# A change to a kernel

A Trainium2 kernel in raw Bass. Each change is traced through the code before it is run; then its result is given, and at the end why.

## The inputs

From the reference program:

~~~python
D_MODEL = 2048
BATCH = 1
SEQ = 256
DEPTH = 2
DEC_BATCH = 1
DEC_SEQ = 64
PAST_LEN = 128
CHUNK = 64
N_META = 16
ROPE_THETA = 10000.0
EPS = 1e-6
Q_BLOCK = 128
N_AB = (DEPTH + 1) // 2
N_CD = DEPTH // 2
A_HEADS = 8
A_KV_HEADS = 2
A_HEAD_DIM = D_MODEL // 2 // A_HEADS
IDX_HEADS = 16
IDX_DIM = 64
TOPK_MAX = 256
B_HEADS = 8
B_Q_RANK = D_MODEL // 4
B_KV_RANK = D_MODEL // 8
B_NOPE = 128
B_ROPE = 64
B_V = D_MODEL // 2 // B_HEADS
C_WIDTH = D_MODEL // 2
C_BLOCKS = 8
C_BLOCK = C_WIDTH // C_BLOCKS
CONV_W = 4
RG_C = 8.0
D_HEADS = 4
D_KDIM = D_MODEL // 2 // D_HEADS
D_VDIM = 256
D_FF = 4 * D_MODEL
AB_SPLITS = [A_HEADS * A_HEAD_DIM, A_KV_HEADS * A_HEAD_DIM, A_KV_HEADS * A_HEAD_DIM,
             IDX_HEADS * IDX_DIM, IDX_DIM, IDX_HEADS, B_Q_RANK, B_KV_RANK, B_ROPE]
AB_IN = sum(AB_SPLITS)
AB_OUT = A_HEADS * A_HEAD_DIM + B_HEADS * B_V
CD_SPLITS = [C_WIDTH, C_WIDTH, D_HEADS * D_KDIM, D_HEADS * D_KDIM, D_HEADS * D_VDIM, D_HEADS * D_VDIM]
~~~

The reference program's inputs, by name, type and shape:

~~~text
x_prompt: float32 [1, 256, 2048]
x_sample: float32 [1, 64, 2048]
cache_a_k: float32 [1, 1, 128, 2, 128]
cache_a_v: float32 [1, 1, 128, 2, 128]
cache_a_kidx: float32 [1, 1, 128, 64]
cache_b_latent: float32 [1, 1, 128, 256]
cache_b_krope: float32 [1, 1, 128, 64]
state_c_conv: float32 [1, 1, 3, 1024]
state_c_h: float32 [1, 1, 1024]
state_d_s: float32 [1, 1, 4, 256, 256]
meta_tokens: float32 [16, 2048]
norm_mix: float32 [2, 2048]
norm_mlp: float32 [2, 2048]
ab_w_in: float32 [1, 2048, 3472]
ab_w_out: float32 [1, 2048, 2048]
a_q_norm: float32 [1, 128]
a_k_norm: float32 [1, 128]
b_q_lat_norm: float32 [1, 512]
b_w_uq: float32 [1, 512, 1536]
b_kv_lat_norm: float32 [1, 256]
b_w_ukv: float32 [1, 256, 2048]
b_qn_norm: float32 [1, 128]
b_qr_norm: float32 [1, 64]
b_kn_norm: float32 [1, 128]
b_kr_norm: float32 [1, 64]
cd_w_in: float32 [1, 2048, 6144]
cd_w_out: float32 [1, 2048, 2048]
c_conv_w: float32 [1, 4, 1024]
c_conv_b: float32 [1, 1024]
c_gate_a_w: float32 [1, 8, 128, 128]
c_gate_a_b: float32 [1, 1024]
c_gate_x_w: float32 [1, 8, 128, 128]
c_gate_x_b: float32 [1, 1024]
c_lambda: float32 [1, 1024]
d_out_norm: float32 [1, 256]
mlp_w_up: float32 [2, 2048, 8192]
mlp_w_down: float32 [2, 8192, 2048]
~~~

## The kernel

This version passes the check below. Parts that the changes do not touch are left out, as marked.

~~~python
from contextlib import ExitStack
import numpy as np
import concourse.bass as bass
from concourse import mybir
F32 = mybir.dt.float32
F32R = mybir.dt.float32r
ACT = mybir.ActivationFunctionType
ALU = mybir.AluOpType
P = 128
D = 2048
KT = D // P
NS_TOK, NMETA, SEQ = 64, 16, 256
TP = NMETA + SEQ
T = NS_TOK + TP
PAST = 128
KEYS = PAST + T
CHUNK = 64
EPS = 1e-6
UNIT = 1024
CU = 8
NR = 4
U_ABIN, N_ABIN = 0, 7
U_UQ = U_ABIN + CU * N_ABIN
U_KN = U_UQ + 6
U_V = U_KN + 2
U_ABOUT = U_V + 2
U_MLP0 = U_ABOUT + 4 * CU
U_CDIN, N_CDIN = U_MLP0 + 32 * CU, 12
GATE_CHUNKS, GATE_AT = (2, 3, 4, 5), 6
U_CDOUT = U_CDIN + N_CDIN * CU + len(GATE_CHUNKS)
U_MLP1 = U_CDOUT + 4 * CU
N_UNITS = U_MLP1 + 32 * CU
G_ABIN = 0
G_ABOUT = G_ABIN + N_ABIN
G_MLP0 = G_ABOUT + 4
G_CDIN = G_MLP0 + 32
G_CDOUT = G_CDIN + N_CDIN
G_MLP1 = G_CDOUT + 4
G_END = G_MLP1 + 32
KA, KK, WI, QI, CKV, VA, CQ, QA = 0, 2, 3, 4, 12, 14, 16, 20
CX, CG, DK, DQ, DV, DG = 0, 8, 16, 24, 32, 40
def cd_chunk(c):
    return U_CDIN + CU * c + sum(g < c for g in GATE_CHUNKS), CU + (c in GATE_CHUNKS)
QT = [(0, 0, 208), (80, 128, 336), (208, 128, 464)]
SEG = [0, 208, 416, 752]
QN = [(0, 80), (80, 208), (208, 336)]
KTILE = [(0, 128), (128, 208), (208, 336), (336, 464)]
TT = [(0, 80), (80, 208), (208, 336)]
SAMPLE = slice(NMETA, NMETA + NS_TOK)
I0, O0 = (NMETA, 80, 208), (0, 320, 576)
NPT = 704
TOPK_S, TOPK_P = (PAST + NS_TOK) // 4, SEQ // 4
NEG, TAKEN = -1e30, -3e38
GAIN = {}
# ... lines 55 to 61 left out
NGAIN = _n
GAMMA = [1.0 - 2.0 ** (-5.0 - h) for h in range(4)]
def at(i, per, c):
    if i is None:
        return c
    return i * per + c
class Chain:
    def __init__(self, eng, sem):
        self.eng, self.sem, self.n = eng, sem, 0
    def mark(self, ins):
        ins.then_inc(self.sem, 1)
        self.n += 1
        return self.n
    def need(self, n):
        self.eng.wait_ge(self.sem, n)
    def link(self, ins):
        self.need(self.mark(ins))
def build(nc, x_in, wstream, gains_in, cst_in, tabs_in, adm_in, ret_in, decq_in,
# ... lines 80 to 82 left out
    with ctx:
        def sem(name):
            return ctx.enter_context(nc.semaphore(name))
        base, end = 16512, 229344
        cur = [base]
        def keep(name, shape, dt=F32):
            t = nc.alloc_sbuf_tensor_at(name, shape, dt, offset=cur[0])
            cur[0] += int(np.prod(shape[1:])) * 4
            cur[0] = (cur[0] + 31) // 32 * 32
            return t
        def place(name, shape, offset, dt=F32):
            size = int(np.prod(shape[1:])) * 4
            assert offset % 32 == 0 and offset + size <= end, (name, offset, size, end)
            return nc.alloc_sbuf_tensor_at(name, shape, dt, offset=offset)
        TB = T * 4
# ... lines 98 to 115 left out
        ident, ones = cst[:, 0, :], cst[:, 1, :]
        decq = place("decq", [P, 4, NS_TOK], tab_at + 2 * TB)
        A = cur[0]
# ... lines 119 to 127 left out
        sdq = place("sdq", [P, T], A + 14 * TB)
        sqq = place("sqq", [P, 12, T], A + 20 * TB)
        rbq = place("rbq", [P, 4, T], A + 24 * TB)
        sdk = place("sdk", [P, KEYS], A + 28 * TB)
        B = A + 2 * KT * TB
# ... lines 133 to 136 left out
        C = B + 28 * TB
# ... lines 138 to 142 left out
        W = C3 + 2 * KEYS * 4
        sqk = place("sqk", [P, 2, 4, KEYS], W)
        acc = place("acc", [P, SEG[3]], W)
        rt = place("rt", [P, 2, SEG[3]], W + SEG[3] * 4)
        sq4 = place("sq4", [P, 4, T], W + SEG[3] * 4)
        rb4 = place("rb4", [P, 4, T], W + 3 * SEG[3] * 4)
        sqm = place("sqm", [P, 4, T], W + 3 * SEG[3] * 4)
        sdr = place("sdr", [P, T], W + 3 * SEG[3] * 4 + 4 * TB)
        pr = place("pr", [P, 3, SEG[3]], W)
        pta = place("pta", [P, 2, 4, P], W + 9 * 1024)
        ptb = place("ptb", [P, 2, 3, P], W + 9 * 1024 + 4096)
        V = W + 9 * 1024 + 4096 + 3072
        kA = place("kA", [P, 2, KEYS], V)
        kk = place("kk", [P, KEYS], V + 2 * KEYS * 4)
        vA = place("vA", [P, 4, 256], V + 3 * KEYS * 4)
        biasA = place("biasA", [P, SEG[3]], V + 3 * KEYS * 4 + 4096)
        sdm = place("sdm", [P, 2, T], V + 3 * KEYS * 4 + 4096 + SEG[3] * 4)
        vB = place("vB", [P, 4, 1024], V)
        pairrow = place("pairrow", [P, 4, P], V + 16384)
        hh = place("hh", [P, 16, T], B, F32R)
        hl = place("hl", [P, 16, T], B + 16 * TB, F32R)
        mt1 = place("mt1", [P, 4, T], B + 32 * TB)
        mt2 = place("mt2", [P, 4, T], B + 36 * TB)
        ssq = place("ssq", [P, 4, T], W)
        sst = place("sst", [P, 4, T], W + 4 * TB)
        z2 = place("z2", [P, 48, T], B)
        xs = place("xs", [P, KT, NS_TOK], B + DG * TB)
        t1 = place("t1", [P, 8, T], B + DG * TB)
# ... lines 171 to 192 left out
        PS = ctx.enter_context(nc.psum_tensor("PS", [P, 8, 512], F32))
        def gcol(name, i=0, rows=slice(0, P)):
            c = GAIN[name] + i
            return gains[rows, c:c + 1]
# ... lines 197 to 207 left out
        pad_zero = sem("pad_zero")
# ... lines 209 to 216 left out
        k_sq, k_ms, k_psum, k_sd, k_rinv, k_turned = (sem("k_sq"), sem("k_ms"), sem("k_psum"), sem("k_sd"),
                                                      sem("k_rinv"), sem("k_turned"))
        qi_turned = sem("qi_turned")
        qa_sq, qa_ms, qa_sd, qa_rinv, qa_bc, qa_turned = (
            sem("qa_sq"), sem("qa_ms"), sem("qa_sd"), sem("qa_rinv"), sem("qa_bc"), sem("qa_turned"))
        qb_sq, qb_ms, qb_sd, qb_rinv, qb_bc, qb_turned = (
            sem("qb_sq"), sem("qb_ms"), sem("qb_sd"), sem("qb_rinv"), sem("qb_bc"), sem("qb_turned"))
        kn_raw, kn_sq, kn_ms, kn_sd, kn_rinv, kn_bc, kn_turned = (
            sem("kn_raw"), sem("kn_sq"), sem("kn_ms"), sem("kn_sd"), sem("kn_rinv"), sem("kn_bc"), sem("kn_turned"))
        kpad_ready, pair_ready = sem("kpad_ready"), sem("pair_ready")
# ... lines 227 to 257 left out
        def halves(k):
            cs = (ALL, LIVE)[k // 2]
            t0 = (DK, DQ)[k // 2] + 4 * (k % 2)
            v = z2[:, t0:t0 + 4, :].rearrange("p (h e) t -> p h e t", e=2)
            cosb, sinb = (tab[:, i, cs].unsqueeze(1).to_broadcast([P, 2, cs.stop - cs.start]) for i in range(2))
            return v[:, :, 0, cs], v[:, :, 1, cs], cosb, sinb, rr[:, :, :, cs]
        X_FINAL = [0, G_MLP0, G_CDIN, G_MLP1]
        NORM_G = [G_ABIN, G_MLP0, G_CDIN, G_MLP1]
        X_PIECES = [(t, t + 1) for t in range(4)] + [(t, t + 2) for t in range(4, KT, 2)]
        ALL, LIVE = slice(0, T), slice(NMETA, T)
        COLS = [ALL, ALL, ALL, LIVE]
        MOVES = ((slice(0, NS_TOK), SAMPLE), (slice(NS_TOK, NS_TOK + NMETA), slice(0, NMETA)),
                 (slice(NMETA + NS_TOK, T),) * 2)
        CD_COLS = [ALL, ALL, LIVE, LIVE, ALL, ALL, LIVE, LIVE, ALL, ALL, LIVE, LIVE]
        def SB(n):
            return 4 * (1 - NORM_G[n] % 2) + 3
        IDX_AT = [(3, 4), (3, 5), (3, 6)] + [(4, k) for k in range(1, 6)]
        @block.sync
        def _(sp):
            def x_piece(i):
                a, b = X_PIECES[i]
                sp.dma_start(x[:, a:b], x_in[:, a:b]).then_inc(x_in_s[i], 16)
# ... lines 280 to 304 left out
        def _(act):
            def split(u, i=None, per=0):
                s = u % NR
                act.wait_ge(stage_full[s], at(i, 16 * per // NR, 16 * (u // NR + 1)))
                if u >= NR:
                    act.wait_ge(unit_done, at(i, per, u - NR + 1))
                act.activation(w_hi[:, s, :], stage[:, s, :], ACT.Copy).then_inc(hi_ready, 1)
            def step(u0, i=None, per=0, last=False, hook=None, each=None):
                for k in range(NR, CU + (0 if last else NR)):
                    split(u0 + k, i, per)
                    if hook and k == NR + 5:
                        hook()
                    if each:
                        each(k)
            def norm_tiles(n, t0, t1):
                for t in range(t0, t1):
                    for src, dst in MOVES if n == 2 else ((COLS[n],) * 2,):
                        e = act.activation(xh[:, t, dst], x[:, t, src], ACT.Copy, scale=gcol("norm", 16 * n + t))
                    e.then_inc(xh_ready, 1)
            def norm_ahead(n):
                def f(k):
                    if k == NR:
                        act.wait_ge(evac, X_FINAL[n] - 1)
                    if k < NR + 6:
                        norm_tiles(n, 2 * (k - NR), 2 * (k - NR) + 2)
                return f
            def norm_rest(n):
                act.wait_ge(evac, X_FINAL[n])
                norm_tiles(n, 12, KT)
            def rms(n):
                def f():
                    act.wait_ge(ssum_done, n + 1)
                    act.activation(rstd[:, COLS[n]], PS[:, SB(n), COLS[n]], ACT.Sqrt, scale=1.0 / D,
                                   bias=gcol("eps")).then_inc(rms_ready, 1)
                return f
# ... lines 340 to 364 left out
                def body(f):
                    for c in range(4):
                        step(u_mlp + CU * c, f, 64, hook=rms(n) if whole and c == 0 else None)
                        g = 16 * L + c
                        act.wait_ge(evac, at(f, 8, g_mlp + c + 1))
                        if not (whole and c == 0 and L == 0):
                            act.wait_ge(hl_ready, at(f, 4, g))
                        act.activation(mt2[:, :, cs], mt1[:, :, cs], ACT.Square).then_inc(hsq_done, 1)
                        act.wait_ge(hsq_done, at(f, 4, g + 1))
                        act.activation(hh[:, 4 * c:4 * c + 4, cs], mt2[:, :, cs], ACT.Copy).then_inc(hh_ready, 1)
                    for c in range(4):
                        step(u_mlp + 32 + CU * c, f, 64, each=ahead if c == 3 else None)
# ... lines 377 to 394 left out
            def x_piece(i):
                act.wait_ge(x_in_s[i], 16)
                norm_tiles(0, *X_PIECES[i])
            def squares(g):
                act.activation(xsq[:, 4 * g:4 * g + 4, :], x[:, 4 * g:4 * g + 4, :], ACT.Square).then_inc(xsq_ready, 1)
# ... lines 400 to 411 left out
            def start_piece(j):
                if 4 <= j < 8:
                    x_piece(j + 2)
                    squares(j - 4)
            def softplus_input():
                lam = gains[:, GAIN["lam"]:GAIN["lam"] + 8]
                act.activation(spt[:, 0, :], lam, ACT.Abs).then_inc(sp_abs, 1)
                act.wait_ge(sp_abs, 1)
                act.activation(spt[:, 1, :], spt[:, 0, :], ACT.Exp, scale=-1.0).then_inc(sp_exp, 1)
            def ab_piece(g, j):
# ... lines 422 to 476 left out
                if (g, j) in ((6, 6), (7, 5)):
                    act.wait_ge(qa_ms, g - 5)
                    act.activation(sdr[0:8], PS[0:8, 4 * (1 - g % 2), 0:T], ACT.Sqrt,
                                   bias=gcol("eps", rows=slice(0, 8))).then_inc(qa_sd, 1)
            for g in range(N_ABIN):
                for j in range(NR, CU + NR):
# ... lines 483 to 503 left out
            for c in range(2):
# ... lines 505 to 507 left out
                k4 = kn[:, 4 * c:4 * c + 4, :]
                act.activation(k4, PS[:, 0:4, 0:KEYS], ACT.Copy).then_inc(kn_raw, 1)
                act.wait_ge(kn_raw, c + 1)
                act.activation(sqk[:, c], k4, ACT.Square).then_inc(kn_sq, 1)
# ... lines 512 to 642 left out
        def _(dve):
            ch = Chain(dve, dchain)
            def split(u, i=None, per=0):
                s = u % NR
                dve.wait_ge(hi_ready, at(i, per, u + 1))
                dve.tensor_tensor(w_lo[:, s, :], stage[:, s, :], w_hi[:, s, :].bitcast(F32),
                                  ALU.subtract).then_inc(lo_ready, 1)
            def step(u0, take, i=None, per=0, last=False, each=None):
                for k in range(NR, CU + (0 if last else NR)):
                    if k == CU + NR - 1:
                        take()
                    split(u0 + k, i, per)
                    if each:
                        each(k)
                if last:
                    take()
            def norm_tiles(n, t0, t1):
                for t in range(t0, t1):
                    dve.wait_ge(xh_ready, 16 * n + t + 1)
                    for src, dst in MOVES if n == 2 else ((COLS[n],) * 2,):
                        e = dve.scalar_tensor_tensor(xl[:, t, dst], x[:, t, src], gcol("norm", 16 * n + t),
                                                     xh[:, t, dst].bitcast(F32), ALU.mult, ALU.subtract)
                    e.then_inc(xl_ready, 1)
            def norm_ahead(n):
                def f(k):
                    if k < NR + 6:
                        norm_tiles(n, 2 * (k - NR), 2 * (k - NR) + 2)
                return f
            def norm_rest(n):
                dve.wait_ge(evac, X_FINAL[n])
                norm_tiles(n, 12, KT)
            def rms(n):
                dve.wait_ge(rms_ready, n + 1)
                ch.link(dve.reciprocal(rstd[:, COLS[n]], rstd[:, COLS[n]]))
            rstd4 = rstd[:].unsqueeze(1).to_broadcast([P, 4, T])
            def banks(g, cs=ALL):
                b = 4 * (g % 2)
                return PS[:, b:b + 4, cs]
            def take_scaled(u0, g, dst, i=None, su=0, sg=0):
                dve.wait_ge(unit_done, at(i, su, u0 + CU))
                dve.tensor_tensor(dst, banks(g), rstd4, ALU.mult).then_inc(evac, 1)
            def take_added(u0, g, c, cs, i=None, su=0):
                dve.wait_ge(unit_done, at(i, su, u0 + CU))
                dst = x[:, 4 * c:4 * c + 4, cs]
                dve.tensor_tensor(dst, banks(g, cs), dst, ALU.add).then_inc(evac, 1)
            z24 = z2[:].rearrange("p (c m) t -> p c m t", m=4)
            def attend(g0, h0, bias, scale, sb):
                pb, ob = 4 - sb, 6 - sb
                for s in range(8 + 3):
                    if g0 == 0 and s == 10:
                        dve.wait_ge(qb_sd, 1)
                        dve.reciprocal(sdq[0:16], sdq[0:16]).then_inc(qb_rinv, 1)
                    if s < 8:
                        g = g0 + s
                        dve.wait_ge(sc_psum, g + 1)
                        if g >= 3:
                            dve.wait_ge(pt_psum, g - 2)
                        for q in range(3):
                            src = PS[:, sb + 2 * (g % 2) + q // 2, SEG[q] - 416 * (q // 2):SEG[q + 1] - 416 * (q // 2)]
                            e = dve.tensor_tensor_reduce(pr[:, g % 3, SEG[q]:SEG[q + 1]], src,
                                                         bias[:, SEG[q]:SEG[q + 1]], scale, TAKEN,
# ... lines 704 to 707 left out
                    if 1 <= s < 9:
                        g = g0 + s - 1
                        dve.wait_ge(p_ready, g + 1)
                        ch.link(dve.reciprocal(rsum[:, g % 3, :], rsum[:, g % 3, :]))
                        for q in range(3):
                            seg = pr[:, g % 3, SEG[q]:SEG[q + 1]]
# ... lines 714 to 722 left out
                    if s >= 3:
                        g = g0 + s - 3
                        dve.wait_ge(moh_ready, g + 1)
                        dve.tensor_tensor(mol[:, h0 + s - 3, :], PS[:, ob + g % 2, 0:T],
                                          moh[:, h0 + s - 3, :].bitcast(F32),
                                          ALU.subtract).then_inc(mol_ready, 1)
            def take_up(u0, g, c, f, whole, L, cs):
                dve.wait_ge(unit_done, at(f, 64, u0 + CU))
                if not (whole and c == 0 and L == 0):
                    dve.wait_ge(hh_ready, at(f, 4, 16 * L + c))
                dve.scalar_tensor_tensor(mt1[:, :, cs], banks(g, cs), 0.0,
                                         rstd[:, cs].unsqueeze(1).to_broadcast([P, 4, cs.stop - cs.start]),
                                         ALU.max, ALU.mult).then_inc(evac, 1)
            def low_h(c, f, L, cs):
                dve.wait_ge(hh_ready, at(f, 4, 16 * L + c + 1))
                dve.tensor_tensor(hl[:, 4 * c:4 * c + 4, cs], mt2[:, :, cs], hh[:, 4 * c:4 * c + 4, cs].bitcast(F32),
                                  ALU.subtract).then_inc(hl_ready, 1)
            def mlp(n, u_mlp, g_mlp, L, whole, last=False, ahead=None):
                cs = COLS[n]
                def body(f):
                    for c in range(4):
                        def take():
                            if whole and c == 0:
                                rms(n)
                            take_up(u_mlp + CU * c, g_mlp + c, c, f, whole, L, cs)
                        step(u_mlp + CU * c, take, f, 64)
                        low_h(c, f, L, cs)
                    for c in range(4):
                        step(u_mlp + 32 + CU * c,
                             lambda: take_added(u_mlp + 32 + CU * c, g_mlp + c, c, cs, f, 64), f, 64,
                             last=last and c == 3, each=ahead if c == 3 else None)
                return body
            dve.memset(warm[:].bitcast(F32), 0.0).then_inc(warm_zero, 1)
            for u in range(2):
                dve.wait_ge(hi_first, u + 1)
                dve.tensor_tensor(w_lo[:, u, 0:512], stage[:, u, 0:512], w_hi[:, u, 0:512].bitcast(F32),
                                  ALU.subtract).then_inc(lo_first, 1)
                if u == 0:
                    dve.wait_ge(gains_in_s, 16)
                norm_tiles(0, 2 * u, 2 * u + 1)
                dve.wait_ge(hi_ready, u + 1)
                dve.tensor_tensor(w_lo[:, u, 512:UNIT], stage[:, u, 512:UNIT], w_hi[:, u, 512:UNIT].bitcast(F32),
                                  ALU.subtract).then_inc(lo_ready, 1)
                norm_tiles(0, 2 * u + 1, 2 * u + 2)
            for u in range(2, NR):
                split(u)
                norm_tiles(0, 2 * u, 2 * u + 2)
            def start_sum(j):
                if 6 <= j < 9:
                    dve.wait_ge(xsq_ready, j - 4)
                    n = 4 * (j - 5)
                    ch.link(dve.tensor_tensor(xsq[:, 0:4], xsq[:, 0:4], xsq[:, n:n + 4], ALU.add))
                if j == 8:
                    ch.link(dve.tensor_tensor(xsq[:, 0:2], xsq[:, 0:2], xsq[:, 2:4], ALU.add))
                    dve.tensor_tensor(ssq[:, 0], xsq[:, 0], xsq[:, 1], ALU.add).then_inc(ssq_ready, 1)
            def softplus():
                u_, z_, z2_ = spt[:, 1, :], spt[:, 2, :], spt[:, 3, :]
                dve.wait_ge(sp_exp, 1)
                ch.link(dve.tensor_scalar(z_, u_, 2.0, None, ALU.add))
                ch.link(dve.reciprocal(z_, z_))
                ch.link(dve.tensor_tensor(z_, z_, u_, ALU.mult))
                ch.link(dve.tensor_tensor(z2_, z_, z_, ALU.mult))
# ... lines 785 to 787 left out
                    ch.link(dve.tensor_scalar(u_, u_, 1.0 / k, None, ALU.add))
                ch.link(dve.tensor_tensor(u_, u_, z_, ALU.mult))
                lam = gains[:, GAIN["lam"]:GAIN["lam"] + 8]
                ch.link(dve.tensor_scalar(z_, lam, -1.0, 0.0, ALU.mult, ALU.max))
                ch.link(dve.scalar_tensor_tensor(u_, u_, 2.0, z_, ALU.mult, ALU.add))
                dve.tensor_scalar(sp8[:, 0, :], u_, 8.0, None, ALU.mult).then_inc(sp_ready, 1)
                dve.tensor_scalar(sp8[:, 1, :], u_, -8.0, None, ALU.mult).then_inc(sp_ready, 1)
            def tabb(k, n):
                return tab[:, k, :].unsqueeze(1).to_broadcast([P, n, T])
            def half_sines(out, q, k, side, gain=None):
                a, b = (slice(0, 64), slice(64, P)) if side == 0 else (slice(64, P), slice(0, 64))
                n = q.shape[1]
                tb = tab[a, k + 1, :].unsqueeze(1).to_broadcast([64, n, T])
                if gain is None:
                    return ch.mark(dve.tensor_tensor(out[b], q[a], tb, ALU.mult))
                return ch.mark(dve.scalar_tensor_tensor(out[b], q[a], gcol(gain, rows=a), tb, ALU.mult, ALU.mult))
            def ab_piece(g, j):
                side = PS[:, 4 * (1 - g % 2):4 * (1 - g % 2) + 4, 0:T]
                if g == 0:
# ... lines 807 to 809 left out
                if g == 1:
# ... lines 811 to 818 left out
                        k_ = zt[:, KK:KK + 1, :]
                        half_sines(rb4[:, 2:3], k_, 2, 0, "kk")
                        half_sines(rb4[:, 2:3], k_, 2, 1, "kk")
                        ch.link(dve.scalar_tensor_tensor(kk_, zt[:, KK, :], gcol("kk"), tab[:, 2, :], ALU.mult,
                                                         ALU.mult))
                        ch.mark(dve.tensor_tensor(kA_, kA_, rb4[:, 0:2], ALU.add))
                        ch.mark(dve.tensor_tensor(kk_, kk_, rb4[:, 2], ALU.add))
                    if j == 7:
                        dve.wait_ge(k_sd, 1)
                        dve.reciprocal(sdr[0:8], sdr[0:8]).then_inc(k_rinv, 1)
                    if j == 10:
                        dve.wait_ge(k_psum, 1)
                        ch.need(ch.n)
                        dve.tensor_tensor(kA_, kA_, PS[:, 1:3, 0:T], ALU.mult).then_inc(k_turned, 1)
                        ch.link(dve.tensor_scalar(sdm[:, 0, :], PS[:, 3, 0:T], gcol("mkr"), gcol("mki"),
                                                  ALU.mult, ALU.add))
                        dve.tensor_tensor(kk_, kk_, sdm[:, 0, :], ALU.mult).then_inc(k_turned, 1)
                if g in (2, 3):
                    q4 = zt4[:, g - 1]
# ... lines 838 to 878 left out
                if g == 5 and j >= 4:
# ... lines 880 to 885 left out
                    ch.link(e)
                    for q in rows:
                        sl = slice(SEG[q], SEG[q + 1])
                        e = dve.match_replace(acc[:, sl], m8[:, q, :], acc[:, sl], TAKEN)
# ... lines 890 to 894 left out
                    return
                q4 = zt4[:, g - 1]
                if (g, j) in ((6, 4), (7, 3)):
                    dve.wait_ge(evac, g)
                    half_sines(rb4, q4, 0, 0, "aq")
                if (g, j) in ((6, 5), (7, 3)):
                    half_sines(rb4, q4, 0, 1, "aq")
                if (g, j) in ((6, 6), (7, 5)):
                    dve.wait_ge(qa_sd, g - 5)
                    dve.reciprocal(sdr[0:8], sdr[0:8]).then_inc(qa_rinv, 1)
                if (g, j) in ((6, 7), (7, 4)):
                    ch.need(ch.n)
                    ch.mark(dve.scalar_tensor_tensor(q4, q4, gcol("aq"), tabb(0, 4), ALU.mult, ALU.mult))
                if (g, j) in ((6, 8), (7, 6)):
                    ch.need(ch.n)
                    ch.mark(dve.tensor_tensor(q4, q4, rb4[:], ALU.add))
                if (g, j) in ((6, 9), (7, 7)):
                    dve.wait_ge(qa_bc, g - 5)
                    ch.need(ch.n)
                    dve.tensor_tensor(q4, q4, side, ALU.mult).then_inc(qa_turned, 1)
                if g == 6 and j == 10:
                    dve.wait_ge(lath_ready, 1)
                    dve.tensor_tensor(qlatl[:], zt[:, CQ:CQ + 4, :], qlath[:].bitcast(F32),
                                      ALU.subtract).then_inc(latl_ready, 1)
            for g in range(N_ABIN):
                def take():
                    if g == 0:
                        rms(0)
                    take_scaled(U_ABIN + CU * g, g, zt4[:, g])
                step(U_ABIN + CU * g, take, each=lambda j: ab_piece(g, j))
            ab_piece(7, 3)
            for k in range(6):
# ... lines 927 to 932 left out
                if k == 3:
                    dve.wait_ge(lath_ready, 2)
                    dve.tensor_tensor(latl[:], lat[:], lath[:].bitcast(F32), ALU.subtract).then_inc(latl_ready, 1)
            dve.wait_ge(bias_ready, 1)
            attend(0, 0, biasA, 128 ** -0.5, 0)
# ... lines 938 to 941 left out
                                             ALU.mult)
                e.then_inc(qb_turned, 1)
                if c < 2:
                    split(U_KN + 4 + c)
            split(U_KN + 6)
            dve.wait_ge(qb_turned, 3)
            half_sines(rbq, q4, 2, 0)
            half_sines(rbq, q4, 2, 1)
            dve.wait_ge(kn_sd, 1)
            dve.reciprocal(sdk[0:8], sdk[0:8]).then_inc(kn_rinv, 1)
            ch.need(ch.n)
            ch.mark(dve.tensor_tensor(q4, q4, tabb(2, 4), ALU.mult))
            ch.need(ch.n)
            dve.tensor_tensor(q4, q4, rbq[:], ALU.add).then_inc(qb_turned, 1)
            split(U_KN + 7)
            for c, t0, bank in ((0, 0, 4), (1, 4, 0)):
                dve.wait_ge(kn_bc, c + 1)
                k_ = kn[:, t0:t0 + 4, :]
                dve.scalar_tensor_tensor(k_, k_, gcol("kn"), PS[:, bank:bank + 4, 0:KEYS], ALU.mult,
                                         ALU.mult).then_inc(kn_turned, 1)
            attend(8, 8, adm, 192 ** -0.5, 4)
# ... lines 963 to 965 left out
            norm_rest(1)
            mlp(1, U_MLP0, G_MLP0, 0, True)(0)
            softplus()
            with dve.Fori(1, 3) as f:
                mlp(1, U_MLP0, G_MLP0, 0, False)(f)
            mlp(1, U_MLP0, G_MLP0, 0, False, ahead=norm_ahead(2))(3)
            def state_queries(h):
                if h >= 2:
                    dve.wait_ge(do_psum, h - 1)
                q8 = z2[:, DQ + 2 * h:DQ + 2 * h + 2, SAMPLE]
                dve.tensor_tensor(qd[:, h % 2], q8, decq[:, h, :].unsqueeze(1).to_broadcast([P, 2, NS_TOK]),
                                  ALU.mult).then_inc(qd_ready, 1)
            norm_rest(2)
            parts = ((0, NS_TOK, 0), (NS_TOK, T, 3))
            def gate_piece(c, j):
                g = c - 2
                if 0 <= g < 4:
# ... lines 983 to 1003 left out
                    if j == 8:
                        dve.wait_ge(xch_ready, g + 1)
                        dve.tensor_tensor(xcl[:], xc[:], xch[:].bitcast(F32), ALU.subtract).then_inc(xcl_ready, 1)
                g = c - 3
                if 0 <= g < 4:
# ... lines 1009 to 1020 left out
                if 7 <= c <= 10:
# ... lines 1022 to 1031 left out
                    if j == 9:
                        dve.wait_ge(rope2_d, 2 * k + 1)
                        dve.wait_ge(rope2_p, 2 * k + 1)
                        dve.tensor_tensor(x1, rr_[:, 0], rr_[:, 1], ALU.subtract).then_inc(rope2_d, 1)
                    if j == 10:
                        dve.wait_ge(rope2_d, 2 * k + 2)
            for c in range(N_CDIN):
                u0, n = cd_chunk(c)
                for j in range(NR, n + NR):
# ... lines 1041 to 1051 left out
                    if c == 11 and j == 9:
                        dve.wait_ge(doh_ready, 1)
                        dve.tensor_tensor(mol[:, 0:8, LIVE], z2[:, CG:CG + 8, LIVE],
                                          moh[:, 0:8, LIVE].bitcast(F32), ALU.subtract).then_inc(dol_ready, 1)
                    if c == 11 and j == 10:
                        dve.wait_ge(dol_ready, 1)
                        state_queries(0)
            def decayed_scores(h):
                dve.wait_ge(ds_psum, h + 1)
                dve.wait_ge(mask_in[h % 2], 16 * (h // 2 + 1))
                dve.tensor_tensor(pT[0:80, h % 2, 0:320], PS[0:80, 3, 0:320], dmask[0:80, h % 2, 0:320],
                                  ALU.mult)
                dve.tensor_tensor(pT[:, h % 2, 320:NPT], PS[:, 4, 0:384], dmask[:, h % 2, 320:NPT],
                                  ALU.mult).then_inc(pT_ready, 1)
            dve.wait_ge(s0_in_s, 16)
            decayed_scores(0)
            for h in range(4):
# ... lines 1069 to 1089 left out
                dve.tensor_tensor(mol[:, 8 + 2 * h:10 + 2 * h, LIVE], dg,
                                  moh[:, 8 + 2 * h:10 + 2 * h, LIVE].bitcast(F32),
                                  ALU.subtract).then_inc(dol_ready, 1)
            dve.wait_ge(x_moved, 1)
            for c in range(4):
# ... lines 1095 to 1102 left out
        def _(pe):
            def product(u, j, kt, rh, rl, first, last, bank0, m=4, cols=ALL):
                s = u % NR
                for o in range(m):
                    c = 512 * j + P * o
                    wh, wl = w_hi[:, s, c:c + P], w_lo[:, s, c:c + P]
                    out = PS[:, bank0 + o, cols]
                    pe.matmul(out, wh, rh, start=first, stop=False)
                    pe.matmul(out, wh, rl, start=False, stop=False)
                    mm = pe.matmul(out, wl, rh, start=False, stop=last)
                return mm
# ... lines 1114 to 1127 left out
            def need_x(n):
                return lambda k: pe.wait_ge(xl_ready, 16 * n + 2 * k + 2)
            def sum_squares(n):
                def f(k=5):
                    if k != 5:
                        return
                    pe.wait_ge(ssq_ready, n + 1)
                    pe.wait_ge(evac, NORM_G[n])
                    pe.matmul(PS[:, SB(n), COLS[n]], ones, ssq[:, 2 if n == 2 else 0, COLS[n]], start=True,
                              stop=True).then_inc(ssum_done, 1)
                return f
            def attend(g0, scores, values, sb, tail):
                pb, ob = 4 - sb, 6 - sb
                for s in range(8 + 3):
# ... lines 1142 to 1166 left out
                    if s >= 3:
# ... lines 1168 to 1173 left out
                        for q, (t0, t1_) in enumerate(QN):
                            out = PS[:, ob + g % 2, t0:t1_]
                            n = t1_ - t0
                            full = {0: [(0, 0)], 1: [(1, 2)], 2: [(2, 2), (3, 3)]}[q]
                            pe.matmul(out, values(h, 1)[0:80], ptb[0:80, g % 2, q, 0:n], start=True,
                                      stop=False)
                            for a, (slot, k) in enumerate(full):
                                mm = pe.matmul(out, values(h, k), pta[:, g % 2, slot, 0:n], start=False,
                                               stop=a == len(full) - 1)
                        mm.then_inc(o_psum, 1)
                    if s >= 8:
                        tail(s)
            def sel(kind, j, n=8):
                c = GAIN[kind] + 15 - j
                return gains[:, c:c + n]
            def spread(out, j, rows, n=8):
                return pe.matmul(out, ident[0:n, j:j + 1].to_broadcast([n, P]), rows, start=True, stop=True)
            def ab_side(g):
                def hook(k):
                    bank = 4 * (1 - g % 2)
                    if (g, k) == (1, 2):
                        pe.wait_ge(evac, 1)
                        pe.wait_ge(k_sq, 1)
                        for j, kind in enumerate(("sel128", "sel128", "sel64")):
                            mm = pe.matmul(PS[0:8, 0, 0:T], sel(kind, j), sq4[:, j, :], start=j == 0,
                                           stop=j == 2)
                        mm.then_inc(k_ms, 1)
                    if (g, k) == (1, 5):
                        pe.wait_ge(k_rinv, 1)
                        for j in range(3):
                            spread(PS[:, 1 + j, 0:T], j, sdr[0:8])
                        for q, (t0, _, _) in enumerate(QT):
                            mm = pe.transpose(PS[:, 0, 16 * q:16 * q + 16], zt[0:16, WI, t0:t0 + P],
                                              ident[0:16, 0:16])
                        mm.then_inc(k_psum, 1)
                    if (g, k) in IDX_AT:
                        n = IDX_AT.index((g, k))
                        if n == 0:
                            pe.wait_ge(qi_turned, 2)
                            pe.wait_ge(kpad_ready, 1)
# ... lines 1214 to 1217 left out
                        for h in (2 * n, 2 * n + 1):
                            b = bank + 2 * (h % 2)
                            for q, (t0, k0, k1) in enumerate(QT):
                                o = SEG[q] - 416 * (q // 2)
# ... lines 1222 to 1224 left out
                    if (g, k) == (4, 6):
# ... lines 1226 to 1230 left out
                        for c in range(2):
                            pe.transpose(PS[0:80, 6, P * c:P * c + P], zt[:, VA + c, 0:80], ident)
                            for t in range(2):
                                a, b = TT[1 + t]
                                mm = pe.transpose(PS[:, 5, 256 * t + P * c:256 * t + P * c + P],
                                                  zt[:, VA + c, a:b], ident)
                        mm.then_inc(va_psum, 1)
                    if (g, k) == (5, 2):
# ... lines 1239 to 1243 left out
                    if (g, k) in ((6, 2), (7, 1)):
                        pe.wait_ge(evac, g)
                        pe.wait_ge(qa_sq, g - 5)
                        for j in range(4):
                            mm = pe.matmul(PS[0:8, bank, 0:T], sel("sel128", j), sq4[:, j, :], start=j == 0,
                                           stop=j == 3)
                        mm.then_inc(qa_ms, 1)
                    if (g, k) in ((6, 4), (7, 3)):
                        pe.wait_ge(qa_rinv, g - 5)
                        for j in range(4):
                            mm = spread(PS[:, bank + j, 0:T], j, sdr[0:8])
                        mm.then_inc(qa_bc, 1)
                return hook
            for g in range(N_ABIN):
                if g == 2:
                    pe.wait_ge(k_turned, 2)
                    pe.wait_ge(tok_copied, 1)
                if g == 4:
                    pe.wait_ge(relu_ready, 6)
                if g == 5:
# ... lines 1264 to 1267 left out
                if g == 0:
                    pe.wait_ge(warm_zero, 1)
                    for n in range(9):
                        pe.matmul(PS[:, 7, :], warm[:, 0:P], warm[:], start=True, stop=True)
                    for u in range(2):
                        for j in range(2):
# ... lines 1274 to 1313 left out
            def scores_a(h, out, t0, k0, k1):
                return pe.matmul(out, zt[:, QA + h, t0:t0 + P], kA[:, h // 4, k0:k1], start=True, stop=True)
            def keys_b(c):
                u = U_KN + c
                pe.wait_ge(lo_ready, u + 1)
                if c:
                    pe.wait_ge(kn_raw, c)
                else:
                    pe.wait_ge(latl_ready, 2)
                    pe.wait_ge(smax, 8)
                for j in range(2):
                    mm = product(u, j, j, lath[:, j, :], latl[:, j, :], j == 0, j == 1, 0, cols=slice(0, KEYS))
                mm.then_inc(unit_done, 1)
            attend(0, scores_a, lambda h, k: vA[:, k, P * (h // 4):P * (h // 4) + P], 0,
                   lambda s: keys_b(0) if s == 9 else None)
            def spread_qb(c):
                if c == 0:
                    pe.wait_ge(mol_ready, 8)
                    pe.wait_ge(qb_rinv, 1)
                    pe.wait_ge(pair_ready, 1)
                else:
                    pe.wait_ge(qb_turned, c)
                for j in range(4):
                    if c < 2:
                        mm = spread(PS[:, 4 + j, 0:T], 4 * c + j, sdq[0:16], 16)
                    else:
                        mm = pe.matmul(PS[:, 4 + j, 0:T], pairrow[0:16, j], sdq[0:16], start=True, stop=True)
                mm.then_inc(qb_bc, 1)
            def values_b(c):
                u = U_V + c
                s = u % NR
                pe.wait_ge(lo_ready, u + 1)
                for k, (a, b) in enumerate(KTILE):
                    out = PS[0:b - a, k, :]
                    for j in range(2):
                        wh, wl = w_hi[:, s, 512 * j:512 * j + 512], w_lo[:, s, 512 * j:512 * j + 512]
                        pe.matmul(out, lath[:, j, a:b], wh, start=j == 0, stop=False)
                        pe.matmul(out, latl[:, j, a:b], wh, start=False, stop=False)
                        mm = pe.matmul(out, lath[:, j, a:b], wl, start=False, stop=j == 1)
                mm.then_inc(unit_done, 1)
# ... lines 1354 to 1361 left out
            for j in range(8):
                mm = pe.matmul(PS[0:8, 4, 0:KEYS], sel("sel128", j), sqk[:, j // 4, j % 4, :], start=j == 0,
                               stop=j == 7)
            mm.then_inc(kn_ms, 1)
            pe.wait_ge(qkv_evac, 4)
            values_b(1)
            pe.wait_ge(kn_rinv, 1)
            for c in range(2):
                if c:
                    pe.wait_ge(qkv_evac, 5)
                for j in range(4):
                    mm = spread(PS[:, 4 * (1 - c) + j, 0:KEYS], 4 * c + j, sdk[0:8])
                mm.then_inc(kn_bc, 1)
            pe.wait_ge(qb_turned, 4)
            def need_heads(k):
                if k == 0:
                    pe.wait_ge(smax, 16)
                    pe.wait_ge(mol_ready, 8)
                if k >= 4:
                    pe.wait_ge(mol_ready, 2 * k + 2)
            def scores_b(h, out, t0, k0, k1):
                pe.wait_ge(kn_turned, 1 + h // 4)
                pe.matmul(out, qb[:, h, t0:t0 + P], kn[:, h, k0:k1], start=True, stop=False)
                return pe.matmul(out, qb[:, 8 + h // 2, t0:t0 + P], kpad[:, 2 + h % 2, k0:k1], start=False,
                                 stop=True)
            attend(8, scores_b, lambda h, k: vB[:, k, P * h:P * h + P], 4,
                   lambda s: chunk(U_ABOUT, G_ABOUT, moh, mol, ks=(s - 8,), need=need_heads))
# ... lines 1389 to 1392 left out
                def body(f):
                    for c in range(4):
                        if whole and c == 1:
                            pe.wait_ge(rms_ready, n + 1)
                        chunk(u_mlp + CU * c, g_mlp + c, xh, xl, f, 64, 8,
                              need=need_x(n) if whole and c == 0 else None,
                              hook=sum_squares(n) if whole and c == 0 else None, cs=COLS[n])
                    for c in range(4):
                        chunk(u_mlp + 32 + CU * c, g_mlp + 4 + c, hh, hl, f, 64, 8, cs=COLS[n],
                              need=(lambda k: pe.wait_ge(hl_ready, at(f, 4, 16 * L + k // 2 + 1)))
                              if c == 0 else None)
# ... lines 1404 to 1458 left out
            def decayed_scores(h, parts=(1, 2, 0)):
                if h:
                    pe.wait_ge(pT_ready, h)
                for j in parts:
                    bank, o, i0 = ((3, 0, I0[0]), (4, 0, I0[1]), (4, 256, I0[2]))[j]
                    a, b = TT[j]
                    for d in range(2):
                        mm = pe.matmul(PS[0:b - a, bank, o:o + T - i0], z2[:, DK + 2 * h + d, a:b],
                                       z2[:, DQ + 2 * h + d, i0:T], start=d == 0, stop=d == 1)
                if 0 in parts:
                    mm.then_inc(ds_psum, 1)
            def prompt_state(h):
                pe.wait_ge(ktok_ready, h + 1)
                for d in range(2):
                    out = PS[:, 5, 256 * d:256 * d + 256]
                    pe.matmul(out, ktok[0:80, h % 2, 0, P * d:P * d + P], vtok[0:80, h % 2, 0, :],
                              start=True, stop=False)
                    for k in (1, 2):
                        mm = pe.matmul(out, ktok[:, h % 2, k, P * d:P * d + P], vtok[:, h % 2, k, :],
                                       start=False, stop=k == 2)
                mm.then_inc(st_psum, 1)
            def sample_state(h):
                if h:
                    pe.wait_ge(osd_ready, h)
                for d in range(2):
                    mm = pe.matmul(PS[:, 0, 256 * d:256 * d + 256], ksam[0:80, P * d:P * d + P],
                                   vtok[0:80, h % 2, 0, :], start=True, stop=True)
                mm.then_inc(st_psum, 1)
# ... lines 1487 to 1506 left out
            def output_squares(h):
                pe.wait_ge(osq_ready, h + 1)
                pe.wait_ge(st_sample, h + 1)
                for e in range(2):
                    mm = pe.matmul(PS[:, 0, LIVE], ones, osq[:, e, LIVE], start=e == 0, stop=e == 1)
                mm.then_inc(oms_psum, 1)
# ... lines 1513 to 1538 left out
        def _(pool):
# ... lines 1540 to 1553 left out
                ch.link(pool.tensor_tensor(ssq[:, 0:2, cs], ssq[:, 0:2, cs], ssq[:, 2:4, cs], ALU.add))
                for src, dst in MOVES if n == 2 else ((cs, cs),):
                    e = pool.tensor_tensor(ssq[:, 2 if n == 2 else 0, dst], ssq[:, 0, src], ssq[:, 1, src], ALU.add)
                e.then_inc(ssq_ready, 1)
            outs = [0]
            def send(dst, src):
                pool.dma_start(dst, src).then_inc(out_s, 16)
                outs[0] += 16
            pool.memset(kpad[:], 0.0).then_inc(pad_zero, 1)
            pool.wait_ge(const_in, 32)
            for j in range(4):
                pair = ident[0:16, 8 + 2 * j:10 + 2 * j].unsqueeze(1).unsqueeze(3).to_broadcast([16, 2, 2, 32])
                e = pool.tensor_copy(pairrow[0:16, j].rearrange("p (r e f) -> p r e f", r=2, e=2), pair)
            e.then_inc(pair_ready, 1)
            pool.wait_ge(k_turned, 2)
            pool.wait_ge(pad_zero, 1)
            pool.wait_ge(past_in, 80)
            for slot, (src, dst) in enumerate(((0, 0), (0, 32), (32, 0), (32, 32))):
                for half in (0, 64):
                    e = pool.tensor_copy(kpad[dst + half:dst + half + 32, slot, :],
                                         kk[src + half:src + half + 32, :])
            e.then_inc(kpad_ready, 1)
            send(k_out, kA[:, :, PAST:])
            send(kk_out, kk[:, PAST:])
            pool.wait_ge(evac, 4)
# ... lines 1579 to 1602 left out
            def gate_input(g):
                pool.wait_ge(gate_ready, 4 * g + 4)
                pool.tensor_tensor(ig[:], ig[:], xc[:], ALU.mult).then_inc(igx_ready, 1)
# ... lines 1606 to 1661 left out
def send_state(pool, h, so, s_out, st_sample, st_prompt, st_out):
    pool.wait_ge(st_sample, h + 1)
    pool.dma_start(s_out[:, 0, h], so[:, h % 2]).then_inc(st_out[h % 2], 16)
    pool.wait_ge(st_prompt, h + 1)
    pool.dma_start(s_out[:, 1, h], so[:, 2 + h % 2]).then_inc(st_out[h % 2], 16)
def constants():
    pos = np.concatenate([PAST + np.arange(NS_TOK), np.arange(TP)]).astype(np.float32)
    order = np.r_[NS_TOK:NS_TOK + NMETA, 0:NS_TOK, NS_TOK + NMETA:T]
    def angles(dim):
        inv = (np.float32(10000.0) ** (-np.arange(0, dim, 2, dtype=np.float32) / np.float32(dim))).astype(np.float32)
        return (inv[:, None] * pos[None, :]).astype(np.float32).astype(np.float64)
    tabs = np.zeros((P, 6, T), np.float32)
    a = np.tile(angles(128), (2, 1))
    tabs[:, 0], tabs[:, 1] = np.cos(a), np.sin(a)
    a = np.tile(angles(64), (4, 1))
# ... lines 1677 to 1715 left out
def kernel(**inputs):
# ... lines 1717 to 1721 left out
    tabs, cst, adm, ret, kdec, decq = constants()
    def cols(v):
        return v.reshape(-1, P).T
    def pair_rows(v):
        return np_.concatenate([v[:32], v[:32], v[32:], v[32:]])[:, None]
# ... lines 1727 to 1746 left out
    def units(m):
        k, n = m.shape
        return m.reshape(k // 256, 2, P, n // 512, 512).transpose(3, 0, 2, 1, 4).reshape(-1, P, UNIT)
    w = a["cd_w_in"][0]
    cd_w = np_.concatenate([w[:, 0:2048], w[:, 3072:4096], w[:, 2048:3072], w[:, 4096:]], 1)
    def mlp_units(i):
        up, down = a["mlp_w_up"][i], a["mlp_w_down"][i]
        return [x_ for f in range(4) for x_ in (units(up[:, D * f:D * f + D]), units(down[D * f:D * f + D]))]
# ... lines 1755 to 1800 left out
    for name, v in ins:
        v = np_.ascontiguousarray(v)
        arrays[f"in_{name}"] = v
        args.append(nc.dram_tensor(f"in_{name}", v.shape, mybir.dt.from_np(v.dtype), kind="ExternalInput").ap())
    for name, shape in outs:
        args.append(nc.dram_tensor(f"out_{name}", shape, F32, kind="ExternalOutput").ap())
    build(nc, *args)
    r = _run(nc, [arrays], core_ids=[0])
    o = {name: np_.asarray(r.results[0][f"out_{name}"]) for name, _ in outs}
    def rows(v):
        return v.transpose(2, 1, 0).reshape(v.shape[2], -1)
    y, k, v, lat = rows(o["y"]), rows(o["k"]), rows(o["v"]), rows(o["lat"])
# ... lines 1813 to 1825 left out
~~~

## The check

Each version is built for the chip and then run in the instruction-level simulator with its race detector on. The run must end, and the outputs must be finite and agree with the reference within bounds. A version can fail by a data race, a semaphore race, a deadlock, NaN or inf, wrong values, a read of memory that it has not written, or a refusal by the build. The simulator fills memory that was never written with NaN and refuses most reads of bytes that still belong to an earlier tile. The race detector takes semaphore waits and drains, with what follows from them, as order. Queue order serves between TensorE's matmuls and transposes, except in the row-tile case below; on another engine it does not order a compute instruction's write after an earlier compute instruction's read, whatever the distance. It also counts as data races, when nothing orders them, two engines on one PSUM bank and 32-partition quadrant, reads included; two matmuls from different row tiles of one tiling mode into one bank and quadrant; and two Pool instructions in which different Q7 cores both read or both write the same 16 partitions, the cores being counted from each operand's start partition. A wait on an engine's compute instruction covers its earlier compute instructions. Most reads of SBUF or PSUM bytes last written under another tensor's name are refused, padding included.

## Change 1, to the kernel above

~~~diff
--- before.py
+++ after.py
@@ -158,7 +158,9 @@
         biasA = place("biasA", [P, SEG[3]], V + 3 * KEYS * 4 + 4096)
         sdm = place("sdm", [P, 2, T], V + 3 * KEYS * 4 + 4096 + SEG[3] * 4)
         vB = place("vB", [P, 4, 1024], V)
-        pairrow = place("pairrow", [P, 4, P], V + 16384)
+        pairrow = place("pairrow", [P, 4, P], V + 16384, F32R)
+        rhl = place("rhl", [P, KEYS], V + 18432, F32R)
+        one_row = place("one_row", [P, 16], V + 18432 + KEYS * 4, F32R)
         hh = place("hh", [P, 16, T], B, F32R)
         hl = place("hl", [P, 16, T], B + 16 * TB, F32R)
         mt1 = place("mt1", [P, 4, T], B + 32 * TB)
@@ -691,7 +693,7 @@
                 for s in range(8 + 3):
                     if g0 == 0 and s == 10:
                         dve.wait_ge(qb_sd, 1)
-                        dve.reciprocal(sdq[0:16], sdq[0:16]).then_inc(qb_rinv, 1)
+                        inverse_split(sdq, 16, T, qb_rinv)
                     if s < 8:
                         g = g0 + s
                         dve.wait_ge(sc_psum, g + 1)
@@ -794,6 +796,11 @@
                 dve.tensor_scalar(sp8[:, 1, :], u_, -8.0, None, ALU.mult).then_inc(sp_ready, 1)
             def tabb(k, n):
                 return tab[:, k, :].unsqueeze(1).to_broadcast([P, n, T])
+            def inverse_split(sd, rows, cols, done):
+                ch.link(dve.reciprocal(sd[0:rows, 0:cols], sd[0:rows, 0:cols]))
+                ch.link(dve.tensor_copy(rhl[0:rows, 0:cols], sd[0:rows, 0:cols]))
+                dve.tensor_tensor(rhl[32:32 + rows, 0:cols], sd[0:rows, 0:cols], rhl[0:rows, 0:cols].bitcast(F32),
+                                  ALU.subtract).then_inc(done, 1)
             def half_sines(out, q, k, side, gain=None):
                 a, b = (slice(0, 64), slice(64, P)) if side == 0 else (slice(64, P), slice(0, 64))
                 n = q.shape[1]
@@ -825,7 +832,8 @@
                         ch.mark(dve.tensor_tensor(kk_, kk_, rb4[:, 2], ALU.add))
                     if j == 7:
                         dve.wait_ge(k_sd, 1)
-                        dve.reciprocal(sdr[0:8], sdr[0:8]).then_inc(k_rinv, 1)
+                        dve.wait_ge(pair_ready, 1)
+                        inverse_split(sdr, 8, T, k_rinv)
                     if j == 10:
                         dve.wait_ge(k_psum, 1)
                         ch.need(ch.n)
@@ -901,7 +909,7 @@
                     half_sines(rb4, q4, 0, 1, "aq")
                 if (g, j) in ((6, 6), (7, 5)):
                     dve.wait_ge(qa_sd, g - 5)
-                    dve.reciprocal(sdr[0:8], sdr[0:8]).then_inc(qa_rinv, 1)
+                    inverse_split(sdr, 8, T, qa_rinv)
                 if (g, j) in ((6, 7), (7, 4)):
                     ch.need(ch.n)
                     ch.mark(dve.scalar_tensor_tensor(q4, q4, gcol("aq"), tabb(0, 4), ALU.mult, ALU.mult))
@@ -948,7 +956,7 @@
             half_sines(rbq, q4, 2, 0)
             half_sines(rbq, q4, 2, 1)
             dve.wait_ge(kn_sd, 1)
-            dve.reciprocal(sdk[0:8], sdk[0:8]).then_inc(kn_rinv, 1)
+            inverse_split(sdk, 8, KEYS, kn_rinv)
             ch.need(ch.n)
             ch.mark(dve.tensor_tensor(q4, q4, tabb(2, 4), ALU.mult))
             ch.need(ch.n)
@@ -1186,8 +1194,9 @@
             def sel(kind, j, n=8):
                 c = GAIN[kind] + 15 - j
                 return gains[:, c:c + n]
-            def spread(out, j, rows, n=8):
-                return pe.matmul(out, ident[0:n, j:j + 1].to_broadcast([n, P]), rows, start=True, stop=True)
+            def spread(out, j, cols):
+                return pe.matmul(out, one_row[0:64, j:j + 1].to_broadcast([64, P]), rhl[0:64, 0:cols], start=True,
+                                 stop=True)
             def ab_side(g):
                 def hook(k):
                     bank = 4 * (1 - g % 2)
@@ -1201,7 +1210,7 @@
                     if (g, k) == (1, 5):
                         pe.wait_ge(k_rinv, 1)
                         for j in range(3):
-                            spread(PS[:, 1 + j, 0:T], j, sdr[0:8])
+                            spread(PS[:, 1 + j, 0:T], j, T)
                         for q, (t0, _, _) in enumerate(QT):
                             mm = pe.transpose(PS[:, 0, 16 * q:16 * q + 16], zt[0:16, WI, t0:t0 + P],
                                               ident[0:16, 0:16])
@@ -1251,7 +1260,7 @@
                     if (g, k) in ((6, 4), (7, 3)):
                         pe.wait_ge(qa_rinv, g - 5)
                         for j in range(4):
-                            mm = spread(PS[:, bank + j, 0:T], j, sdr[0:8])
+                            mm = spread(PS[:, bank + j, 0:T], j, T)
                         mm.then_inc(qa_bc, 1)
                 return hook
             for g in range(N_ABIN):
@@ -1330,14 +1339,13 @@
                 if c == 0:
                     pe.wait_ge(mol_ready, 8)
                     pe.wait_ge(qb_rinv, 1)
-                    pe.wait_ge(pair_ready, 1)
                 else:
                     pe.wait_ge(qb_turned, c)
                 for j in range(4):
                     if c < 2:
-                        mm = spread(PS[:, 4 + j, 0:T], 4 * c + j, sdq[0:16], 16)
+                        mm = spread(PS[:, 4 + j, 0:T], 4 * c + j, T)
                     else:
-                        mm = pe.matmul(PS[:, 4 + j, 0:T], pairrow[0:16, j], sdq[0:16], start=True, stop=True)
+                        mm = pe.matmul(PS[:, 4 + j, 0:T], pairrow[0:64, j], rhl[0:64, 0:T], start=True, stop=True)
                 mm.then_inc(qb_bc, 1)
             def values_b(c):
                 u = U_V + c
@@ -1370,7 +1378,7 @@
                 if c:
                     pe.wait_ge(qkv_evac, 5)
                 for j in range(4):
-                    mm = spread(PS[:, 4 * (1 - c) + j, 0:KEYS], 4 * c + j, sdk[0:8])
+                    mm = spread(PS[:, 4 * (1 - c) + j, 0:KEYS], 4 * c + j, KEYS)
                 mm.then_inc(kn_bc, 1)
             pe.wait_ge(qb_turned, 4)
             def need_heads(k):
@@ -1560,13 +1568,17 @@
                 pool.dma_start(dst, src).then_inc(out_s, 16)
                 outs[0] += 16
             pool.memset(kpad[:], 0.0).then_inc(pad_zero, 1)
+            pool.memset(rhl[:].bitcast(F32), 0.0).then_inc(pad_zero, 1)
             pool.wait_ge(const_in, 32)
-            for j in range(4):
-                pair = ident[0:16, 8 + 2 * j:10 + 2 * j].unsqueeze(1).unsqueeze(3).to_broadcast([16, 2, 2, 32])
-                e = pool.tensor_copy(pairrow[0:16, j].rearrange("p (r e f) -> p r e f", r=2, e=2), pair)
+            pool.wait_ge(pad_zero, 2)
+            for a in (0, 32):
+                pool.tensor_copy(one_row[a:a + 32], ident[a:a + 32, a:a + 16])
+                for j in range(4):
+                    c = a + 8 + 2 * j
+                    pair = ident[a:a + 32, c:c + 2].unsqueeze(1).unsqueeze(3).to_broadcast([32, 2, 2, 32])
+                    e = pool.tensor_copy(pairrow[a:a + 32, j].rearrange("p (r e f) -> p r e f", r=2, e=2), pair)
             e.then_inc(pair_ready, 1)
             pool.wait_ge(k_turned, 2)
-            pool.wait_ge(pad_zero, 1)
             pool.wait_ge(past_in, 80)
             for slot, (src, dst) in enumerate(((0, 0), (0, 32), (32, 0), (32, 32))):
                 for half in (0, 64):
~~~

### Trace

1. The hunks in order.
- Placement: `pairrow` becomes F32R. New `rhl` [P, 464] sits at V+18432, and new `one_row` [P, 16] sits at V+18432+1856.
- `attend` step 10: the reciprocal of `sdq` becomes `inverse_split(sdq, 16, T, qb_rinv)`.
- New `inverse_split`: reciprocal, rounded copy to `rhl[0:rows]`, remainder to `rhl[32:32+rows]`.
- (1,7): waits `pair_ready`, then splits `sdr`. (6,6)/(7,5): splits `sdr`. Before `kn_rinv`: splits `sdk`.
- PE `spread`: K=64, `one_row` against `rhl`, with its five call sites changed. PE loses `wait_ge(pair_ready, 1)`.
- Pool: `rhl` memset is a second `pad_zero`; the wait becomes 2 and moves up. `one_row` and `pairrow` are filled in two 32-row blocks.

2. Placement. `pairrow` is 4·128·4 = 2048 bytes, so it ends at V+18432, where `rhl` starts. `rhl` takes 464·4 = 1856 bytes (58·32) and ends at V+20288. `one_row` adds 64 bytes, to V+20352. Both offsets meet the modulo 32 assertion if V does, and `pairrow` already relies on that. The other printed V names end lower: `biasA` at V+12672, `sdm` at V+15360, `vB` at V+16384. `z2` ends at B+64512, while V+18432 is at least B+37632+3712+16384+18432 = B+76160. The growth is 1920 bytes. C3 and the kept tensors are in left-out lines, so the total and any overlay at this spot cannot be formed. This stays a residual risk.

3. Do the selectors choose the right rows? For a=0, `ident[0:32, 0:16]` has a one at (i, i) for i<16, and rows 16 to 31 are zero. For a=32, `ident[32:64, 32:48]` puts a one at row 32+i, column i. Column j therefore picks rows j and 32+j, giving high plus low. `pairrow` at a=0, j=3: c=14, rows 14 and 15. At a=32, j=3: c=46, rows 46 and 47, which are 32+14 and 32+15. The source is [32,1,2,1] broadcast to [32,2,2,32], matching the rearranged output of 128 columns. Values agree with the old `pair` scheme.

4. Is every byte that K=64 reads written and finite? `rhl` rows 0:64 include 8:32 and 40:64, which the first split does not touch. `pool.memset(rhl[:].bitcast(F32), 0.0)` writes all of them under that name. At the `kn` split, rows 8 to 15 and 40 to 47 still hold the `qb` inverses. Columns j of 0..7 have zeros there, and the leftovers are finite, so their product is zero. `kn` uses 464 columns, and the split writes all 464. `one_row[0:64]` and `pairrow[0:64]` are fully written by the two passes over a. No NaN enters.

5. Does the memset race with DVE or the Pool copies? Pool waits `pad_zero` for 2; the two increments come from the two memsets, so 2 needs both. `pair_ready` sits on the last copy and covers earlier ones. DVE waits it before its first `rhl` write. PE waits `k_rinv` before its first `spread`, so `one_row` and `pairrow` are ordered through DVE. The removed PE wait before `spread_qb` protected `pairrow`; the `k_rinv` wait at (1,5) already gives that order.

6. Q7 cores. The full-height memset uses core 2 on partitions 32-47; the a=32 copies start at 32 and so use core 0 there. The Trainium skill's GPSIMD page says successive Pool instructions do not synchronise the cores, so a semaphore wait is needed. `pool.wait_ge(pad_zero, 2)` stands between them. Blocks a=0 and a=32 touch disjoint partitions, for reads and writes alike. The later `kpad` copies also start at 0, 32, 64 and 96 with 32 rows, so each group has the same core assignment; the old `pad_zero` wait before them is satisfied by the earlier one. Later Pool work follows `k_turned`, itself after `pair_ready`.

7. Can the new waits lock? Pool needs `const_in` and its own memsets before `pair_ready`, nothing that DVE does at or after (1,7). DVE reaches (1,7) independently of Pool's later `k_turned` wait. No cycle. An unseen engine waiting on `pad_zero` at 1 cannot be excluded, but no printed one does.

8. Shared `rhl`, write after read. The old code had `sdr`, `sdq` and `sdk` apart; now one buffer serves all.
- k to first qa: PE reads, `k_psum`; DVE waits `k_psum` at (1,10), before (6,6).
- First to second qa: `qa_bc` 1 is waited at (6,9), before (7,5).
- Second qa to qb: `qa_bc` 2 is waited at (7,7); the loop calling it is left out, but it precedes `attend(0, ...)`, whose scores need those queries.
- qb to kn: PE makes three reads, c=0,1,2. DVE's `qb_turned` work on each c multiplies by banks that `qb_bc` announces; its wait is in left-out lines. `dve.wait_ge(qb_turned, 3)` then stands before `inverse_split(sdk, ...)`. The third multiply cannot properly precede `qb_bc` 3, so the reads are done.

DVE's own earlier read of `rhl[0:rows]` also needs order against the next copy. That read carries `done`, PE waits it, and PE's completion returns to DVE, which closes it.

9. Inside `inverse_split`: the reciprocal is linked, the copy is linked, and the subtraction reads both after a wait. `sdr` is now read by DVE last, where PE read it before. ACT rewrites it after `qa_ms`; PE signals `qa_ms` 1 after waiting `k_rinv`, and `qa_ms` 2 at (7,1) after waiting `qa_rinv` 1 at (6,4). The DVE read is ordered both times. The function is defined below `attend`, but the call happens after the definition.

10. Operand legality. The subtraction has both SBUF inputs starting in quadrant 0 and output at partition 32, so the different-quadrant hang on the VectorE page does not apply. High and low go to F32R tensors, read back with `bitcast(F32)` as for `w_hi`. The F32 memset view of an F32R tensor matches `warm`. Both matmul operands are F32R; N is 336 or 464, within one bank. Output banks are unchanged and K=64 starts at partition 0, so no second row tile appears. The Trainium skill does not say whether a zero-step F32R stationary operand is restricted; this stays slightly open.

11. Accuracy: the old product was fp32; the new is 1·high + 1·low, with low recovering what rounding dropped. Errors stay near the split used for weights.

12. Weighing. No printed line gives a failure. The riskiest access is the `sdk` split overwriting `rhl` after three query spreads, closed by `dve.wait_ge(qb_turned, 3)` with the bank dependence behind it. Remaining risks are space or overlay in unseen lines and the broadcast F32R operand. The forecast is a pass.

Verdict before the run: it passes the check (chance of passing: 82 in 100).

### Result

The version passed the check. It also gave the right result on a Trainium2 chip.

## Why change 1 passed

A near version failed with a data race:

~~~text
RaceCondition: Serialization hazard (Pool instruction with Q7 core 2 writing SBUF partitions 32-47 then Pool instruction with Q7 core 0 writing SBUF partitions 32-47): the earlier instruction is Pool instruction #6 and engine Pool is only synchronized with Pool instructions through #4 when the current instruction issues; two Q7 cores both reading, or both writing, the same 16 SBUF partitions at the same time can corrupt data and hang the Pool engine (seen on trn2 hardware). Make the Pool engine wait for the earlier instruction's completion before it issues the current one.
Earlier instruction:
I-25488 :  PL Memset out=[dt.float32@rhl_104_set:[[464, 128], [1, 464]]] mode=Const constant=0 
[cut]
~~~

From that version to this one:

~~~diff
--- before.py
+++ after.py
@@ -1569,6 +1569,7 @@
                 outs[0] += 16
             pool.memset(kpad[:], 0.0).then_inc(pad_zero, 1)
-            pool.memset(rhl[:].bitcast(F32), 0.0)
+            pool.memset(rhl[:].bitcast(F32), 0.0).then_inc(pad_zero, 1)
             pool.wait_ge(const_in, 32)
+            pool.wait_ge(pad_zero, 2)
             for a in (0, 32):
                 pool.tensor_copy(one_row[a:a + 32], ident[a:a + 32, a:a + 16])
@@ -1579,5 +1580,4 @@
             e.then_inc(pair_ready, 1)
             pool.wait_ge(k_turned, 2)
-            pool.wait_ge(pad_zero, 1)
             pool.wait_ge(past_in, 80)
             for slot, (src, dst) in enumerate(((0, 0), (0, 32), (32, 0), (32, 32))):
~~~

The easiest place to break is the new full-height `pool.memset(rhl[:].bitcast(F32), 0.0)`, followed on Pool by copies that start at partition 32. The cores are counted from each operand's start partition, so the memset writes partitions 32-47 with core 2, while `pool.tensor_copy(one_row[a:a + 32], ...)` at a=32 writes them with core 0. Different tensors do not help, because the hazard concerns the partitions. The message states this rule. The GPSIMD page adds that consecutive Pool instructions are no barrier between cores.

In this version the memset carries `.then_inc(pad_zero, 1)` and `pool.wait_ge(pad_zero, 2)` stands before the loop. Two memsets give two increments, so 2 means both are complete.

The near version had neither the second increment nor that wait. Its message names the `rhl` Memset as the earlier instruction, #6, with Pool synchronised only through #4. The later instruction is cut off; likely it is the `one_row` copy at a=32, the first at that start.

In the kernel before the change, the early copies wrote only `pairrow[0:16, j]`, core 0 on partitions 0-15, as in the `kpad` memset. Its `kpad` copies at other starts came after a `pad_zero` wait.

The trace in hindsight. The forecast was right. Step 6 decided it: core 2 against core 0 on partitions 32-47, closed by `pool.wait_ge(pad_zero, 2)`.

Step 1 is false in "its five call sites changed": `spread` has four, and the `pairrow` product is a direct `pe.matmul`.

Step 2 could not form the space total. Step 8 leaned on left-out lines for the `qb_turned` work and for the call at (7,7). Step 11's error estimate was a guess. The simulator pass settles placement, the `rhl` reuse and accuracy within the check, and the build took the broadcast F32R operand of step 10. The separate chip run gave the right result. Step 12 ranked the `rhl` reuse as riskiest, while the near version broke at the Pool memset.

To carry over. When a full-height Pool memset is added before Pool copies that start at partition 32, count the cores from each operand's start partition and find a completed-semaphore wait or an explicit drain between them, even when the tensors differ.
